# A change to a kernel

A Trainium2 kernel in raw Bass for eight cores. Each change is traced through the code before it is run; then its result is given, and at the end why.

## The inputs

From the reference program:

~~~python
D_MODEL = 2048
BATCH = 1
SEQ = 8192
DEPTH = 1
CHUNK = 128
A_HEADS = 8
A_HEAD_DIM = D_MODEL // A_HEADS
A_WIDTH = A_HEADS * A_HEAD_DIM
POOL_WINDOWS = (2, 4, 8, 16)
B_GROUPS = len(POOL_WINDOWS)
B_GROUP_DIM = D_MODEL // 8
B_WIDTH = B_GROUPS * B_GROUP_DIM
IN_COLS = 2 * A_WIDTH + B_WIDTH + 2 * D_MODEL
FFN_DIM = 5632
CONV_WIDTH = 3
N_MOD = 6
EPS = 1e-6
kernel_name = "hybrid_sgu_pool_convffn_block"
def setup_inputs(seed: int = 0) -> dict:
    key = jax.random.key(seed)
    ks = jax.random.split(key, 24)
    f32 = jnp.float32
    L, D = DEPTH, D_MODEL
    def nrm(k, shape, scale):
        return jax.random.normal(k, shape, f32) * scale
    def gain(k, shape):
        return 1.0 + 0.02 * jax.random.normal(k, shape, f32)
    return {
        "x": jax.random.normal(ks[0], (BATCH, SEQ, D), f32),
        "c": jax.random.normal(ks[1], (BATCH, D), f32),
        "w_ada": nrm(ks[2], (L, D, N_MOD * D), 0.5 * D ** -0.5),
        "b_ada": nrm(ks[3], (L, N_MOD * D), 0.01),
        "g_pre_mix": gain(ks[4], (L, D)),
        "g_post_mix": gain(ks[5], (L, D)),
        "w_in": nrm(ks[6], (L, D, IN_COLS), D ** -0.5),
        "ln_v_g": gain(ks[7], (L, A_WIDTH)),
        "ln_v_b": nrm(ks[8], (L, A_WIDTH), 0.01),
        "w_spatial": nrm(ks[9], (L, A_HEADS, CHUNK, CHUNK), CHUNK ** -0.5),
        "b_spatial": gain(ks[10], (L, A_HEADS, CHUNK)),
        "w_pool": nrm(ks[11], (L, B_GROUPS, B_GROUP_DIM, B_GROUP_DIM), B_GROUP_DIM ** -0.5),
        "pool_scale": gain(ks[12], (L, B_WIDTH)),
        "w_branch_a": nrm(ks[13], (L, A_WIDTH, D), A_WIDTH ** -0.5),
        "w_branch_b": nrm(ks[14], (L, B_WIDTH, D), B_WIDTH ** -0.5),
        "w_out": nrm(ks[15], (L, D, D), D ** -0.5),
        "g_pre_ffn": gain(ks[16], (L, D)),
        "g_post_ffn": gain(ks[17], (L, D)),
        "w_up": nrm(ks[18], (L, D, 2 * FFN_DIM), D ** -0.5),
        "conv_w": nrm(ks[19], (L, CONV_WIDTH, 2 * FFN_DIM), CONV_WIDTH ** -0.5),
        "conv_b": nrm(ks[20], (L, 2 * FFN_DIM), 0.01),
        "w_down": nrm(ks[21], (L, FFN_DIM, D), FFN_DIM ** -0.5),
    }
~~~

## The kernel

This version passes the check below. Parts that the changes do not touch are left out, as marked.

~~~python
import contextlib
import numpy as np
import concourse.bass as bass
import concourse.mybir as mybir
from concourse.bass_utils import run_bass_kernel_spmd
F32 = mybir.dt.float32
BF16 = mybir.dt.bfloat16
AF = mybir.ActivationFunctionType
ALU = mybir.AluOpType
AX = mybir.AxisListType
NCORE = 8
D = 2048
KC = 16
TOK = 1024
TM = 1152
NCH = 9
NE = 1026
FFN = 5632
NG = 4
GB = 11
EPS = 1e-6
POOL_WINDOWS = (2, 4, 8, 16)
V_GPM, V_GQM, V_GPF, V_GQF, V_PS, V_CW, V_CB = 0, 16, 32, 48, 64, 72, 72 + 264
NV = 72 + 264 + 88
UP_PCS = ((0, 512), (512, 512), (1024, 384))
def down_pcs(k):
    return ((0, 640), (640, 640), (1280, 640), (1920, 128)) if k == NG - 1 else ((0, 512), (512, 512), (1024, 512), (1536, 512))
# ... lines 28 to 38 left out
def weight_offsets():
    out = {}
    for name, blocks in weight_layout().items():
        off = 0
        for b in blocks:
            out[(name,) + b] = off
            off += 128 * b[1] * b[3]
        out[name] = off
    return out
class Plan:
    ENGS = ("pe", "act", "dve", "pool", "sp")
    def __init__(self):
        self.q = {e: [] for e in self.ENGS}
        self.cnt = {e: 0 for e in self.ENGS}
        self.waited = {e: {} for e in self.ENGS}
        self.semnames = list(self.ENGS)
    def new_sem(self, name):
        self.cnt[name] = 0
        self.semnames.append(name)
        return name
    def _waits(self, eng, deps):
        for d in deps:
            if d is None:
                continue
            s, v = d
            if v <= 0 or self.waited[eng].get(s, 0) >= v:
                continue
            self.waited[eng][s] = v
            self.q[eng].append(("w", s, v))
    def op(self, eng, fn, deps=(), signal=True):
        self._waits(eng, deps)
        if signal:
            self.cnt[eng] += 1
            self.q[eng].append(("o", fn, eng, 1))
            return (eng, self.cnt[eng])
        self.q[eng].append(("o", fn, None, 0))
        return None
    def dma(self, eng, fn, sem, deps=()):
        self._waits(eng, deps)
        self.cnt[sem] += 16
        self.q[eng].append(("o", fn, sem, 16))
        return (sem, self.cnt[sem])
    def wait(self, eng, deps):
        self._waits(eng, deps)
    def emit(self, block, sems):
        def run(engname, e):
            for it in self.q[engname]:
                if it[0] == "w":
                    e.wait_ge(sems[it[1]], it[2])
                else:
                    ins = it[1](e)
                    if it[2] is not None:
                        ins.then_inc(sems[it[2]], it[3])
# ... lines 92 to 97 left out
        if self.q["pool"]:
            block.gpsimd(lambda e: run("pool", e))
        if self.q["sp"]:
            block.sync(lambda e: run("sp", e))
DEBUG = False
def build_program():
    nc = bass.Bass("TRN2", target_bir_lowering=False)
    dbg = {}
    if DEBUG:
        for nm, n in (("dbg_h", 16 * 1152), ("dbg_vn", 9 * 2048), ("dbg_sg", 16 * 1026), ("dbg_mg", 16 * 1026), ("dbg_q", 8 * 1026)):
            dbg[nm] = nc.dram_tensor(nm, [128, n], BF16, kind="ExternalOutput").ap()
    def din(name, shape, dt=F32):
        return nc.dram_tensor(name, list(shape), dt, kind="ExternalInput").ap()
    xT = din("xT", [D, TM])
    c_col = din("c_col", [128, KC])
    b_ada_fm = din("b_ada_fm", [128, 96])
    vec_fm_d = din("vec_fm", [128, NV])
    ln_rows = din("ln_rows", [2, D])
    bs_exp_d = din("bs_exp", [1, 2048])
    wsT_d = din("wsT", [128, 8 * 128])
    tri_d = din("tri", [128, 128])
    poolA_d = din("poolA", [128, 16 * 128])
    wpool_d = din("wpool", [128, 4 * 2 * 256])
    hmask_d = din("hmask", [128, 1])
    w_off = weight_offsets()
    w_dram = {name: din(name, [w_off[name]]) for name in weight_layout()}
    w_ada, w_in, w_ba, w_bb, w_out, w_up, w_down = ("w_ada", "w_in", "w_branch_a", "w_branch_b", "w_out", "w_up", "w_down")
    outT = nc.dram_tensor("outT", [D, TOK], F32, kind="ExternalOutput").ap()
    P = Plan()
    P.new_sem("dbg")
    def dump(nm, src2d, deps):
        if DEBUG:
            P.dma("sp", lambda e: e.dma_start(out=dbg[nm][:, :], in_=src2d), "dbg", deps=deps)
    for s in ("ring0", "ring1", "ring2", "ring3", "ld", "ldp", "ld2s", "ld2h", "ldc", "xin", "st", "fin", "xp0", "xp1", "xp2"):
        P.new_sem(s)
    with contextlib.ExitStack() as es:
        def sb(name, shape, dt):
            return es.enter_context(nc.sbuf_tensor(name, list(shape), dt))
        R1 = sb("R1", [128, 34848], BF16)
        RC = sb("RC", [128, 16416], BF16)
        RD = sb("RD", [128, 18432], BF16)
        RING = sb("RING", [128, 3 * 8192], BF16)
        SC = sb("SC", [128, 4104], F32)
        ps = es.enter_context(nc.psum_tensor("ps", [128, 4096], F32))
        def bview(reg, off_b, nbytes, dt):
            a = reg[:, off_b // 2:(off_b + nbytes) // 2]
            return a if dt == BF16 else a.bitcast(F32)
        def v3(ap2, k):
            return ap2.rearrange("p (k n) -> p k n", k=k)
        gu = v3(bview(R1, 0, 32832, BF16), 16)
# ... lines 148 to 163 left out
        NACT = GB + 2
        actb = v3(bview(RD, 0, NACT * 2048, BF16), NACT)
        hT = v3(bview(RD, 0, 36864, BF16), 16)
        h2T = ya
# ... lines 168 to 170 left out
        mod_fm = sb("mod_fm", [128, 96], F32)
# ... lines 172 to 174 left out
        gs_m, ggm, gsf, ggf = (derived[:, 0:16], derived[:, 16:32], derived[:, 32:48], derived[:, 48:64])
        ccol = sb("ccol", [128, KC], F32)
        scb = sb("scb", [128, KC], BF16)
        epst = sb("epst", [128, 1], F32)
        hmask = sb("hmask_sb", [128, 1], F32)
# ... lines 180 to 186 left out
        def scv(off, n, dt=F32):
            a = SC[:, off:off + n]
            return a if dt == F32 else a.bitcast(BF16)
        sems = {n: es.enter_context(nc.semaphore(n)) for n in P.semnames}
# ... lines 191 to 193 left out
        def _load(spec, side=None, deps=()):
            w_ap, r0, nk, c0, ncols = spec
            if side is None:
                s = ring_order.pop(0)
                flat, sem, deps = ring_flat[s][:, 0:nk * ncols], "ring%d" % s, ring_free[s]
                ring_free[s] = []
            else:
                s, flat, sem = None, side_flat[side][:, 0:nk * ncols], "ring3"
            dst = flat.rearrange("p (k n) -> p k n", k=nk)
            off = w_off[(w_ap, r0, nk, c0, ncols)]
            src = w_dram[w_ap][off:off + 128 * nk * ncols].rearrange("(p n) -> p n", p=128)
            tok = P.dma("pool", lambda e: e.dma_start(out=flat, in_=src), sem, deps=deps)
            return s, dst, tok
        def load_piece(w_ap, r0, nk, c0, ncols):
            return _load((w_ap, r0, nk, c0, ncols))
        def free_slot(s, tok):
            ring_free[s] = [tok]
            ring_order.append(s)
        bank_free = [[] for _ in range(8)]
        blk_next = [0]
        tm_next = [0]
        def bank(b):
            return ps[:, b * 512:(b + 1) * 512]
        def alloc_blk():
            i = blk_next[0] % 2
            blk_next[0] += 1
            deps = bank_free[3 * i] + bank_free[3 * i + 1] + bank_free[3 * i + 2]
            return i, deps
        def blk_view(i, n):
            return ps[:, 3 * i * 512:(3 * i + 3) * 512].rearrange("p (k n) -> p k n", k=3)[:, :, 0:n]
        def set_blk_free(i, toks):
            for b in range(3):
                bank_free[3 * i + b] = list(toks)
        def alloc_tm():
            b = tm_next[0] % 6
            tm_next[0] += 1
            return b, bank_free[b]
        pe_hooks = []
        def fm_block(lhsTs, rhs_fn, pieces, deps, kdeps=None):
# ... lines 233 to 250 left out
        PCS_H = [(126, 342), (468, 342), (810, 342)]
        PCS_E = [(0, 342), (342, 342), (684, 342)]
        PCS_T = [(0, 512), (512, 512)]
        def all_ad():
            return [("act", P.cnt["act"]), ("dve", P.cnt["dve"]), ("pool", P.cnt["pool"])]
# ... lines 256 to 259 left out
        ldc_all = ("ldc", P.cnt["ldc"])
# ... lines 261 to 275 left out
        for kc in range(KC):
# ... lines 277 to 282 left out
        for kc in range(KC):
# ... lines 284 to 291 left out
            sq_free[b] = [stat_tok]
        def inv_rms(dst, src, deps):
            t_s = P.op("act", lambda e: e.activation(out=dst, in_=src, func=AF.Sqrt, bias=epst[:], scale=1.0), deps=list(deps) + [t_ms])
            return t_s, P.op("dve", lambda e: e.reciprocal(out=dst, in_=dst), deps=[t_s])
        t_s0, t_r0 = inv_rms(v3(rstd0, 3), blk_view(st_i, 384), [stat_tok])
        set_blk_free(st_i, [t_s0])
        mod_tok = [None] * 24
# ... lines 299 to 301 left out
        mod_turn = [None]
        def mod_piece(j):
            s, wt, t_w = load_piece(w_ada, 0, KC, j * 512, 512)
            tok = None
            for kc in range(KC):
                r = kc % 4
                tok = P.op("pe", lambda e, kc=kc, wt=wt, r=r: e.matmul(ps[32 * r:32 * r + 1, 3584:4096], lhsT=scb[:, kc:kc + 1], rhs=wt[:, kc, :],
                                                                       start=(kc < 4), stop=(kc >= KC - 4)),
                           deps=[t_w, t_sc, t_ones, mod_row_free[0]] if kc == 0 else (), signal=(kc == KC - 1))
            free_slot(s, tok)
            t_hi = P.op("dve", lambda e: e.tensor_copy(out=modhl[0][:], in_=ps[:, 3584:4096]), deps=[tok, mod_hl_free[0]])
            t_lo = P.op("dve", lambda e: e.tensor_tensor(out=modhl[1][:], in0=ps[:, 3584:4096], in1=modhl[0][:], op=ALU.subtract), deps=[t_hi])
            mod_row_free[0] = t_lo
            def turn():
                tok = None
                for q in range(4):
                    for i in range(2):
                        tok = P.op("pe", lambda e, q=q, i=i: e.matmul(ps[:, 3072 + q:3072 + q + 1], lhsT=modhl[i][:, q * 128:(q + 1) * 128],
                                                                      rhs=sel4[:, 0:1], start=(i == 0), stop=(i == 1)),
                                   deps=[t_lo, t_ones, mod_col_free[0]] + bank_free[6] if q + i == 0 else (), signal=(q + i == 4))
                mod_hl_free[0] = tok
                t_m = P.op("dve", lambda e, j=j: e.tensor_tensor(out=mod_fm[:, 4 * j:4 * j + 4], in0=ps[:, 3072:3076],
                                                                in1=bada[:, 4 * j:4 * j + 4], op=ALU.add), deps=[tok, ldc_all])
                mod_col_free[0] = t_m
                bank_free[6] = [t_m]
                bank_free[7] = [t_m]
                mod_tok[j] = t_m
            mod_turn[0] = turn
        def mod_finish():
            if mod_turn[0] is not None:
                t = mod_turn[0]
                mod_turn[0] = None
                t()
# ... lines 335 to 341 left out
        for kc in range(KC):
# ... lines 343 to 361 left out
        mod_queue = list(range(8, 24))
        mod_ctr = [0]
        def maybe_mod(every=2, limit=20):
            mod_ctr[0] += 1
            if mod_queue and mod_queue[0] < limit and mod_ctr[0] % every == 0:
                mod_piece(mod_queue.pop(0))
# ... lines 368 to 440 left out
        def evac_copy(i, out3, deps):
            k = evac_rr[0] % 2
            evac_rr[0] += 1
            if k == 0:
                t = P.op("act", lambda e: e.activation(out=out3, in_=blk_view(i, 342), func=AF.Copy), deps=deps)
            else:
                t = P.op("dve", lambda e: e.tensor_copy(out=out3, in_=blk_view(i, 342)), deps=deps)
            set_blk_free(i, [t])
            return t
# ... lines 450 to 571 left out
        hT_dead = st9["last_pe"]
        gates_done = all_ad()
        PN = 342
        t_ggm = P.op("dve", lambda e: e.tensor_tensor(out=ggm, in0=mod_fm[:, 32:48], in1=vec[:, V_GQM:V_GQM + 16], op=ALU.mult),
                     deps=[mod_tok[11], ldc_all])
        t_gsf = P.op("dve", lambda e: e.scalar_tensor_tensor(out=gsf, in0=mod_fm[:, 64:80], scalar=1.0, in1=vec[:, V_GPF:V_GPF + 16],
                                                             op0=ALU.add, op1=ALU.mult), deps=[mod_tok[19], ldc_all])
        def sc_bufs(off, n, count, dt):
            size = n // 2 if dt == BF16 else n
            return [SC[:, off + i * size:off + (i + 1) * size].bitcast(BF16) if dt == BF16 else SC[:, off + i * size:off + (i + 1) * size]
                    for i in range(count)]
        sqm = sc_bufs(0, PN, 4, BF16)
        sqx = sc_bufs(4 * 171, PN, 8, BF16)
        rstd_m, rstd_x = sc_bufs(12 * 171, PN, 2, F32)
        tf = sc_bufs(12 * 171 + 2 * PN, PN, 4, F32)
        sqm_free = [[] for _ in sqm]
        sqx_free = [[] for _ in sqx]
        tf_free = [[] for _ in tf]
        rstd_m_free = list(gates_done)
        rstd_x_free = list(gates_done)
        mix_buf = [part_f32[0], part_f32[2], part_f32[0]]
        x_buf = part_f32[1]
        part_free = {0: gates_done, 2: gates_done}
        x_free = gates_done
        x_tok = [None] * 3
        h2_tok = [None] * 3
        spill_tok = [None] * 3
        later = []
        def run_later(n):
            for _ in range(n):
                if later:
                    later.pop(0)()
        def load_x(t):
            for q in range(2):
                P.dma("sp", lambda e, q=q: e.dma_start(out=x_buf[:, q * 8:(q + 1) * 8, :],
                                                       in_=xT[q * 1024:(q + 1) * 1024, 126 + t * PN:126 + (t + 1) * PN].rearrange("(k p) n -> p k n", p=128)),
                      "xp%d" % t, deps=x_free)
            x_tok[t] = ("xp%d" % t, P.cnt["xp%d" % t])
        def mix_chain(t, m, t_stat):
            t_s, t_r = inv_rms(rstd_m, bank(6)[:, 0:PN], [t_stat, t_ggm] + rstd_m_free)
            bank_free[6] = [t_s]
            xm_tok = []
            state = {}
            def stat2(b, t_sq):
                def go():
                    tok = P.op("pe", lambda e: e.matmul(bank(7)[:, 0:PN], lhsT=ones_bf[:], rhs=sqx[b % 8], start=(b == 0), stop=(b == KC - 1)),
                               deps=[t_sq] + (bank_free[7] if b == 0 else []))
                    sqx_free[b % 8] = [tok]
                    state["tok"] = tok
                return go
            def chunk(b):
                t_a = P.op("dve", lambda e: e.scalar_tensor_tensor(out=m[:, b, :], in0=m[:, b, :], scalar=ggm[:, b:b + 1], in1=rstd_m,
                                                                   op0=ALU.mult, op1=ALU.mult), deps=[t_r])
                t_x = P.op("dve", lambda e: e.tensor_tensor(out=m[:, b, :], in0=m[:, b, :], in1=x_buf[:, b, :], op=ALU.add), deps=[t_a, x_tok[t]])
                xm_tok.append(t_x)
                rstd_m_free[:] = [t_a]
                t_sq = P.op("act", lambda e: e.activation(out=sqx[b % 8], in_=m[:, b, :], func=AF.Square), deps=[t_x] + sqx_free[b % 8])
                return stat2(b, t_sq)
            def spill(q):
                lo = 2 if t == 0 else 0
                return P.dma("sp", lambda e: e.dma_start(out=outT[q * 512:(q + 1) * 512, t * PN + lo - 2:(t + 1) * PN - 2].rearrange("(k p) n -> p k n", p=128),
                                                         in_=m[:, q * 4:(q + 1) * 4, lo:PN]), "st", deps=[xm_tok[-1]])
            def finish():
                t_s2, t_r2 = inv_rms(rstd_x, bank(7)[:, 0:PN], [state["tok"], t_gsf] + rstd_x_free)
                bank_free[7] = [t_s2]
                for b in range(KC):
                    f = b % 4
                    t_a = P.op("dve", lambda e, b=b, f=f: e.scalar_tensor_tensor(out=tf[f], in0=m[:, b, :], scalar=gsf[:, b:b + 1], in1=rstd_x,
                                                                                 op0=ALU.mult, op1=ALU.mult), deps=[t_r2] + tf_free[f])
                    t_h = P.op("act", lambda e, b=b, f=f: e.activation(out=h2T[:, t, b, :], in_=tf[f], func=AF.Identity,
                                                                       bias=mod_fm[:, 48 + b:49 + b], scale=1.0), deps=[t_a, mod_tok[15], part_pe[t]])
                    tf_free[f] = [t_h]
                    rstd_x_free[:] = [t_a]
                if t == 0:
                    t_h = P.op("dve", lambda e: e.tensor_scalar(out=h2T[:, 0, :, 0:2], in0=h2T[:, 0, :, 0:2], scalar1=hmask[:, 0:1], scalar2=None, op0=ALU.mult),
                               deps=[t_h, ldc_all])
                h2_tok[t] = t_h
                part_free[0 if t != 1 else 2] = [t_a, spill_tok[t]]
            def pair(b):
                def go():
                    gos = [chunk(b), chunk(b + 1)]
                    if b % 4 == 2:
                        spill_tok[t] = spill(b // 4)
                    if b == KC - 2:
                        x_free[:] = [xm_tok[-1]]
                        if t < 2:
                            load_x(t + 1)
                    pending.append(gos)
                return go
            pending = []
            def step(b):
                def go():
                    if b < KC:
                        pair(b)()
                    if len(pending) > (1 if b < KC else 0):
                        for g in pending.pop(0):
                            g()
                    if b >= KC and not pending:
                        finish()
                return go
            for b in range(0, KC + 2, 2):
                later.append(step(b))
        x_free = list(x_free)
        load_x(0)
        wo = []
        for g in range(4):
            spec = ("w_out", 0, KC, g * 512, 512)
            wo.append(load_piece(*spec) if g < 3 else _load(spec, "mix", [hT_dead]))
        part_pe = [None] * 3
        nev = [0]
        for t in range(3):
            m = mix_buf[t]
            mfree = list(part_free[0 if t != 1 else 2])
            prev = None
            for blk in range(KC):
                s, wt, t_w = wo[blk // 4]
                bl = blk % 4
                b, bdeps = alloc_tm()
                for kc in range(KC):
                    tok = P.op("pe", lambda e, b=b, kc=kc, wt=wt, bl=bl, t=t: e.matmul(bank(b)[:, 0:PN], lhsT=wt[:, kc, bl * 128:(bl + 1) * 128],
                                                                                      rhs=ya[:, t, kc, :], start=(kc == 0), stop=(kc == KC - 1)),
                               deps=[t_w, merged_ready] + bdeps if kc == 0 else (), signal=(kc == KC - 1))
                q = blk % 4
                if nev[0] % 2 == 0:
                    t_e = P.op("act", lambda e, b=b, blk=blk, m=m: e.activation(out=m[:, blk, :], in_=bank(b)[:, 0:PN], func=AF.Copy), deps=[tok] + mfree)
                else:
                    t_e = P.op("dve", lambda e, b=b, blk=blk, m=m: e.tensor_copy(out=m[:, blk, :], in_=bank(b)[:, 0:PN]), deps=[tok] + mfree)
                nev[0] += 1
                bank_free[b] = [t_e]
                t_sq = P.op("act", lambda e, blk=blk, m=m, q=q: e.activation(out=sqm[q], in_=m[:, blk, :], func=AF.Square),
                            deps=[t_e] + gates_done + sqm_free[q])
                def stat(blk=blk, q=q, t_sq=t_sq):
                    tk = P.op("pe", lambda e: e.matmul(bank(6)[:, 0:PN], lhsT=ones_bf[:], rhs=sqm[q], start=(blk == 0), stop=(blk == KC - 1)),
                              deps=[t_sq] + (bank_free[6] if blk == 0 else []))
                    sqm_free[q] = [tk]
                    return tk
                if prev is not None:
                    prev()
                prev = stat
                run_later(1)
                if t == 2 and bl == 3 and blk < 12:
                    free_slot(s, tok)
            part_pe[t] = tok
            if t < 2:
                last_stat = prev
                def start_chain(t=t, m=m, last_stat=last_stat):
                    mix_chain(t, m, last_stat())
                later.append(start_chain)
        mix_dead = tok
        last_stat = prev
        def start_chain_c():
            mix_chain(2, mix_buf[2], last_stat())
        later.append(start_chain_c)
        def ffn_up_specs(k, half):
            col_base = half * FFN + k * GB * 128
            return [("w_up", 0, KC, col_base + pc0, pn) for (pc0, pn) in UP_PCS]
        down_last = {}
        act_ready = {}
        def act_slot(k, m):
            return actb[:, (k * GB + m) % NACT, :]
        def act_deps(k, m):
            if k == 0:
                return [mix_dead]
            d = down_last.get(k - 1 if m >= 2 else k - 2)
            return [d if d is not None else mix_dead]
        def conv(half, k, m, raw, cbuf, t_raw, cb_free_toks, c0, n):
            mg = k * GB + m
            cwc = V_CW + (half * 44 + mg) * 3
            cbc = V_CB + half * 44 + mg
            dst = act_slot(k, m)[:, c0:c0 + n]
            t_c0 = P.op("act", lambda e: e.activation(out=cbuf, in_=raw[:, 2:n + 2], func=AF.Identity, bias=vec[:, cbc:cbc + 1], scale=vec[:, cwc + 2:cwc + 3]),
                        deps=[t_raw, ldc_all] + cb_free_toks)
            t_c1 = P.op("dve", lambda e: e.scalar_tensor_tensor(out=cbuf, in0=raw[:, 1:n + 1], scalar=vec[:, cwc + 1:cwc + 2], in1=cbuf,
                                                                op0=ALU.mult, op1=ALU.add), deps=[t_c0])
            t_c2 = P.op("dve", lambda e: e.scalar_tensor_tensor(out=cbuf, in0=raw[:, 0:n], scalar=vec[:, cwc:cwc + 1], in1=cbuf,
                                                                op0=ALU.mult, op1=ALU.add), deps=[t_c1])
            if half == 0:
                t_o = P.op("act", lambda e: e.activation(out=dst, in_=cbuf, func=AF.Gelu_apprx_tanh), deps=[t_c2] + act_deps(k, m))
            else:
                t_o = P.op("dve", lambda e: e.tensor_tensor(out=dst, in0=dst, in1=cbuf, op=ALU.mult), deps=[t_c2] + act_ready[(k, m)])
            return t_c2, t_o
        up0 = [load_piece(*sp_) for sp_ in ffn_up_specs(0, 0)]
        up0_blocks = [(up0[p], bl) for p in range(3) for bl in range(UP_PCS[p][1] // 128)]
        NAB = 2 * PN
        rawAB = [bview(R1, 43776 + i * 2736, 2736, F32) for i in range(2)]
        cbAB = [bview(R1, 43776 + 5472 + i * 2728, 2728, F32) for i in range(2)]
        rawC = [bview(R1, 43776 + 10928 + i * 1376, 1376, F32) for i in range(2)]
        cbC = [bview(R1, 43776 + 13680 + i * 1368, 1368, F32) for i in range(2)]
        ctail = bview(R1, 43776 + 16416, 8 * GB, F32).rearrange("p (m n) -> p m n", n=2)
        raw_free = [[], []]
        cbf = [[], []]
        tail_tok = [None] * GB
        b_done = None
        for m in range(GB):
            (s, wt, t_w), bl = up0_blocks[m]
            i, bdeps = alloc_blk()
            first = True
            if m:
                run_later(1)
            for kc in range(KC):
                for t in range(2):
                    last = kc == KC - 1 and t == 1
                    tok = P.op("pe", lambda e, i=i, t=t, kc=kc, wt=wt, bl=bl: e.matmul(bank(3 * i + t)[:, 0:PN], lhsT=wt[:, kc, bl * 128:(bl + 1) * 128],
                                                                                      rhs=h2T[:, t, kc, :], start=(kc == 0), stop=(kc == KC - 1)),
                               deps=([t_w, h2_tok[0], h2_tok[1]] + bdeps) if first else (), signal=last)
                    first = False
            run_later(1)
            b = m % 2
            t_st = P.op("act", lambda e, i=i, b=b: e.activation(out=v3(rawAB[b], 2), in_=blk_view(i, PN)[:, 0:2, :], func=AF.Copy),
                        deps=[tok] + raw_free[b] + part_free[2])
            set_blk_free(i, [t_st])
            tail_tok[m] = P.op("dve", lambda e, b=b, m=m: e.tensor_copy(out=ctail[:, m, :], in_=rawAB[b][:, NAB - 2:NAB]), deps=[t_st] + part_free[2])
            t_c2, t_o = conv(0, 0, m, rawAB[b], cbAB[b], t_st, cbf[b], 0, NAB - 2)
            raw_free[b] = [t_c2]
            cbf[b] = [t_o]
            act_ready[(0, m)] = [t_o]
        while later:
            run_later(1)
        raw_free = [[], []]
        cbf = [[], []]
        for m in range(GB):
            (s, wt, t_w), bl = up0_blocks[m]
            bk, bdeps = alloc_tm()
            for kc in range(KC):
                tok = P.op("pe", lambda e, bk=bk, kc=kc, wt=wt, bl=bl: e.matmul(bank(bk)[:, 0:PN], lhsT=wt[:, kc, bl * 128:(bl + 1) * 128],
                                                                               rhs=h2T[:, 2, kc, :], start=(kc == 0), stop=(kc == KC - 1)),
                           deps=[t_w, h2_tok[2]] + bdeps if kc == 0 else (), signal=(kc == KC - 1))
            b = m % 2
            t_hd = P.op("dve", lambda e, b=b, m=m: e.tensor_copy(out=rawC[b][:, 0:2], in_=ctail[:, m, :]), deps=[tail_tok[m]] + raw_free[b])
            t_st = P.op("act", lambda e, bk=bk, b=b: e.activation(out=rawC[b][:, 2:PN + 2], in_=bank(bk)[:, 0:PN], func=AF.Copy),
                        deps=[tok, t_hd] + raw_free[b])
            bank_free[bk] = [t_st]
            t_c2, t_o = conv(0, 0, m, rawC[b], cbC[b], t_st, cbf[b], NAB - 2, PN)
            raw_free[b] = [t_c2]
            cbf[b] = [t_o]
# ... lines 807 to 815 left out
        nblk = [0]
        def up_block(k, half, m, wt, t_w, bl):
            i, tok = fm_block([wt[:, kc, bl * 128:(bl + 1) * 128] for kc in range(KC)],
                              lambda kc, c0, n: h2T[:, c0 // PN, kc, :], PCS_E, [t_w])
            b = nblk[0] % 2
            nblk[0] += 1
            t_st = P.op("act", lambda e: e.activation(out=v3(stg[b], 3), in_=blk_view(i, PN), func=AF.Copy), deps=[tok] + stg_free[b])
            set_blk_free(i, [t_st])
            t_c2, t_o = conv(half, k, m, stg[b], cb[b], t_st, cb_free[b], 0, TOK)
            stg_free[b] = [t_c2]
            cb_free[b] = [t_o]
            act_ready[(k, m)] = [t_o]
            return tok
        y_ready = [None] * KC
        held = None
        for k in range(NG):
            for half in (0, 1):
# ... lines 833 to 835 left out
                for p, sp_ in enumerate(ffn_up_specs(k, half)):
                    if held is not None:
                        s, wt, t_w = held
                        held = None
                        bl0 = 1
                        m = 1
                    else:
                        s, wt, t_w = load_piece(*sp_)
                        bl0 = 0
                    for bl in range(bl0, sp_[4] // 128):
                        tok = up_block(k, half, m, wt, t_w, bl)
                        m += 1
                    free_slot(s, tok)
            if k < NG - 1:
                held = load_piece(*ffn_up_specs(k + 1, 0)[0])
                up_block(k + 1, 0, 0, held[1], held[2], 0)
                for q, (c0, n) in enumerate(down_pcs(k)):
                    s, wt, t_w = load_piece("w_down", k * GB, GB, c0, n)
                    for ob in range(n // 128):
                        o = c0 // 128 + ob
                        i, tok = fm_block([wt[:, kc, ob * 128:(ob + 1) * 128] for kc in range(GB)],
                                          lambda kc, c0, n, k=k: act_slot(k, kc)[:, c0:c0 + n], PCS_T, [t_w],
                                          kdeps=[act_ready[(k, kc)][-1] for kc in range(GB)])
                        src = ps[:, 3 * i * 512:(3 * i + 2) * 512]
                        if k == 0:
                            if o % 2:
                                t_y = P.op("dve", lambda e, o=o, src=src: e.tensor_copy(out=yT[:, o, :], in_=src), deps=[tok, spill_all] + first_done)
                            else:
                                t_y = P.op("act", lambda e, o=o, src=src: e.activation(out=yT[:, o, :], in_=src, func=AF.Copy), deps=[tok, spill_all] + first_done)
                        else:
                            t_y = P.op("dve", lambda e, o=o, src=src: e.tensor_tensor(out=yT[:, o, :], in0=src, in1=yT[:, o, :], op=ALU.add),
                                       deps=[tok, y_ready[o]])
                        set_blk_free(i, [t_y])
                        y_ready[o] = t_y
                    free_slot(s, tok)
                    if mod_queue and (q == 0 or (k == 0 and q == 2)):
                        mod_piece(mod_queue.pop(0))
                down_last[k] = tok
        k = NG - 1
        t_ggf = P.op("dve", lambda e: e.tensor_tensor(out=ggf, in0=mod_fm[:, 80:96], in1=vec[:, V_GQF:V_GQF + 16], op=ALU.mult),
                     deps=[mod_tok[23], ldc_all])
        wd = []
        for j, (c0, n) in enumerate(down_pcs(k)):
            spec = ("w_down", k * GB, GB, c0, n)
            wd.append(load_piece(*spec) if j < 3 else _load(spec, "down", [mix_dead]))
        up_done = all_ad()
        sqy = [SC[:, i * 256:(i + 1) * 256].bitcast(BF16) for i in range(4)]
        sqy_free = [list(up_done) for _ in range(4)]
        rstd_y = [SC[:, 1024:1536], SC[:, 1536:1792], SC[:, 1792:2048]]
        fin_q = []
        P.op("act", lambda e: e.activation(out=rstd_y[0][:, 0:1], in_=epst[:], func=AF.Sqrt), deps=up_done)
        def finish_part(j, c0, n, t_stat):
            t_s, t_r = inv_rms(rstd_y[j][:, 0:n], bank(6 + j % 2)[:, 0:n], [t_stat, t_ggf] + up_done)
            bank_free[6 + j % 2] = [t_s]
            def one(o):
                def go():
                    t_a = P.op("dve", lambda e: e.scalar_tensor_tensor(out=yT[:, o, c0:c0 + n], in0=yT[:, o, c0:c0 + n], scalar=ggf[:, o:o + 1],
                                                                       in1=rstd_y[j][:, 0:n], op0=ALU.mult, op1=ALU.mult), deps=[t_r])
                    if o % 4 == 3:
                        P.dma("pool", lambda e: e.dma_start(out=outT[(o - 3) * 128:(o + 1) * 128, c0:c0 + n].rearrange("(k p) n -> p k n", p=128),
                                                            in_=yT[:, o - 3:o + 1, c0:c0 + n], accum_op=ALU.add), "fin", deps=[t_a, spill_all])
                return go
            for o in range(KC):
                fin_q.append(one(o))
        parts = ((0, 512), (512, 256), (768, 256))
        stat_q = []
        nsq = [0]
        for j, (c0, n) in enumerate(parts):
            for o in range(KC):
                pc = min(o // 5, 3)
                s, wt, t_w = wd[pc]
                ob = o - 5 * pc
                bk, bdeps = alloc_tm()
                for kc in range(GB):
                    tok = P.op("pe", lambda e, bk=bk, kc=kc, wt=wt, ob=ob, c0=c0, n=n: e.matmul(bank(bk)[:, 0:n], lhsT=wt[:, kc, ob * 128:(ob + 1) * 128],
                                                                                                rhs=act_slot(NG - 1, kc)[:, c0:c0 + n], start=(kc == 0), stop=(kc == GB - 1)),
                               deps=([t_w] + bdeps if kc == 0 else []) + act_ready[(k, kc)], signal=(kc == GB - 1))
# ... lines 913 to 917 left out
                t_sq = P.op("act", lambda e, o=o, q=q, c0=c0, n=n: e.activation(out=sqy[q][:, 0:n], in_=yT[:, o, c0:c0 + n], func=AF.Square),
                            deps=[t_y] + sqy_free[q])
                def stat(j=j, c0=c0, n=n, o=o, q=q, t_sq=t_sq):
                    tk = P.op("pe", lambda e: e.matmul(bank(6 + j % 2)[:, 0:n], lhsT=ones_bf[:], rhs=sqy[q][:, 0:n], start=(o == 0), stop=(o == KC - 1)),
                              deps=[t_sq] + (bank_free[6 + j % 2] if o == 0 else []))
                    sqy_free[q] = [tk]
                    if o == KC - 1:
                        finish_part(j, c0, n, tk)
# ... lines 926 to 933 left out
        while fin_q:
            fin_q.pop(0)()
        P.wait("sp", [("fin", P.cnt["fin"])])
        if DEBUG:
            P.wait("sp", [("dbg", P.cnt["dbg"])])
        P.emit(block, sems)
    return nc
_NC_CACHE = {}
def _pool_mats(first_core):
    A = np.zeros((4, 4, 128, 128), np.float32)
    for gi, win in enumerate(POOL_WINDOWS):
        for t in range(128):
            for j in range(t - win + 1, t + 1):
                if j >= 0:
                    A[2, gi, j, t] += 1.0 / win
                else:
                    A[3, gi, 128 + j, t] += 1.0 / win
            A[2, gi, t, t] -= 1.0
            cnt = min(t + 1, win)
            for j in range(max(0, t - win + 1), t + 1):
                A[0, gi, j, t] += 1.0 / cnt
            A[0, gi, t, t] -= 1.0
    if not first_core:
        A[0] = A[2]
        A[1] = A[3]
    return np.ascontiguousarray(A.transpose(2, 0, 1, 3).reshape(128, 16 * 128))
def kernel(x, c, w_ada, b_ada, g_pre_mix, g_post_mix, w_in, ln_v_g, ln_v_b, w_spatial, b_spatial,
# ... lines 961 to 964 left out
    S = x.shape[1]
    assert S == NCORE * TOK
    def fm(v, nblk):
        return np.asarray(v, f).reshape(nblk, 128).T
# ... lines 969 to 977 left out
    common = {
# ... lines 979 to 984 left out
        "tri": np.ascontiguousarray(np.triu(np.ones((128, 128), f))),
        "wpool": np.ascontiguousarray(np.asarray(w_pool[0], f).reshape(4, 2, 128, 256).transpose(2, 0, 1, 3).reshape(128, 2048)),
    }
    weights = {"w_ada": w_ada, "w_in": w_in, "w_branch_a": w_branch_a, "w_branch_b": w_branch_b, "w_out": w_out, "w_up": w_up, "w_down": w_down}
    for name, blocks in weight_layout().items():
        w = np.asarray(weights[name][0], f)
        common[name] = np.concatenate([
            w[r0 * 128:(r0 + nk) * 128, c0:c0 + n].reshape(nk, 128, n).transpose(1, 0, 2).reshape(-1)
            for (r0, nk, c0, n) in blocks])
    in_maps = []
    for core in range(NCORE):
        m = dict(common)
        m["xT"] = np.ascontiguousarray(xpad[core * TOK:core * TOK + TM].T)
        m["poolA"] = _pool_mats(core == 0)
        m["hmask"] = np.full((128, 1), 0.0 if core == 0 else 1.0, f)
        in_maps.append(m)
    if "nc" not in _NC_CACHE:
        _NC_CACHE["nc"] = build_program()
    res = run_bass_kernel_spmd(_NC_CACHE["nc"], in_maps, core_ids=list(range(NCORE)))
    if DEBUG:
        _NC_CACHE["dbg"] = [{k: np.asarray(v) for k, v in r.items() if k.startswith("dbg_")} for r in res.results]
    outs = [np.asarray(r["outT"], f) for r in res.results]
    full = np.concatenate(outs, axis=1).T
    return np.ascontiguousarray(full[None], f)
~~~

## The check

Each version is built for the chip and then run in the instruction-level simulator with its race detector on. The run must end, and the outputs must be finite and agree with the reference within bounds. A version can fail by a data race, a semaphore race, a deadlock, NaN or inf, wrong values, a read of memory that it has not written, or a refusal by the build. The simulator fills memory that was never written with NaN and refuses most reads of bytes that still belong to an earlier tile. The race detector takes semaphore waits and drains, with what follows from them, as order. Queue order serves between TensorE's matmuls and transposes, except in the row-tile case below; on another engine it does not order a compute instruction's write after an earlier compute instruction's read, whatever the distance. It also counts as data races, when nothing orders them, two engines on one PSUM bank and 32-partition quadrant, reads included; two matmuls from different row tiles of one tiling mode into one bank and quadrant; and two Pool instructions in which different Q7 cores both read or both write the same 16 partitions, the cores being counted from each operand's start partition. A wait on an engine's compute instruction covers its earlier compute instructions. Most reads of SBUF or PSUM bytes last written under another tensor's name are refused, padding included.

## Change 1, to the kernel above

~~~diff
--- before.py
+++ after.py
@@ -109,6 +109,7 @@
     def din(name, shape, dt=F32):
         return nc.dram_tensor(name, list(shape), dt, kind="ExternalInput").ap()
     xT = din("xT", [D, TM])
+    xP = din("xP", [3, 128, 16 * 342])
     c_col = din("c_col", [128, KC])
     b_ada_fm = din("b_ada_fm", [128, 96])
     vec_fm_d = din("vec_fm", [128, NV])
@@ -202,7 +203,7 @@
             dst = flat.rearrange("p (k n) -> p k n", k=nk)
             off = w_off[(w_ap, r0, nk, c0, ncols)]
             src = w_dram[w_ap][off:off + 128 * nk * ncols].rearrange("(p n) -> p n", p=128)
-            tok = P.dma("pool", lambda e: e.dma_start(out=flat, in_=src), sem, deps=deps)
+            tok = P.dma("pool", lambda e: e.dma_start(out=flat, in_=src, max_dma_last_dim=4096), sem, deps=deps)
             return s, dst, tok
         def load_piece(w_ap, r0, nk, c0, ncols):
             return _load((w_ap, r0, nk, c0, ncols))
@@ -582,13 +583,18 @@
                     for i in range(count)]
         sqm = sc_bufs(0, PN, 4, BF16)
         sqx = sc_bufs(4 * 171, PN, 8, BF16)
-        rstd_m, rstd_x = sc_bufs(12 * 171, PN, 2, F32)
-        tf = sc_bufs(12 * 171 + 2 * PN, PN, 4, F32)
+        tf = sc_bufs(12 * 171, PN, 4, F32)
+        rstd_m, rstd_x = bank(4)[:, 0:PN], bank(5)[:, 0:PN]
         sqm_free = [[] for _ in sqm]
         sqx_free = [[] for _ in sqx]
         tf_free = [[] for _ in tf]
-        rstd_m_free = list(gates_done)
-        rstd_x_free = list(gates_done)
+        rstd_m_free = gates_done + bank_free[4]
+        rstd_x_free = gates_done + bank_free[5]
+        mid_next = [0]
+        def alloc_mid():
+            b = mid_next[0] % 4
+            mid_next[0] += 1
+            return b, bank_free[b]
         mix_buf = [part_f32[0], part_f32[2], part_f32[0]]
         x_buf = part_f32[1]
         part_free = {0: gates_done, 2: gates_done}
@@ -603,15 +609,20 @@
                     later.pop(0)()
         def load_x(t):
             for q in range(2):
-                P.dma("sp", lambda e, q=q: e.dma_start(out=x_buf[:, q * 8:(q + 1) * 8, :],
-                                                       in_=xT[q * 1024:(q + 1) * 1024, 126 + t * PN:126 + (t + 1) * PN].rearrange("(k p) n -> p k n", p=128)),
+                P.dma("sp", lambda e, q=q: e.dma_start(out=x_buf[:, q * 8:(q + 1) * 8, :].rearrange("p k n -> p (k n)"),
+                                                       in_=xP[t, :, q * 8 * PN:(q + 1) * 8 * PN]),
                       "xp%d" % t, deps=x_free)
             x_tok[t] = ("xp%d" % t, P.cnt["xp%d" % t])
-        def mix_chain(t, m, t_stat):
-            t_s, t_r = inv_rms(rstd_m, bank(6)[:, 0:PN], [t_stat, t_ggm] + rstd_m_free)
-            bank_free[6] = [t_s]
+        def mix_chain(t, m, get_stat):
             xm_tok = []
             state = {}
+            pending = []
+            def root():
+                state["s"] = P.op("act", lambda e: e.activation(out=rstd_m, in_=bank(6)[:, 0:PN], func=AF.Sqrt, bias=epst[:], scale=1.0),
+                                  deps=[get_stat(), t_ggm] + rstd_m_free)
+                bank_free[6] = [state["s"]]
+            def invert():
+                state["r"] = P.op("dve", lambda e: e.reciprocal(out=rstd_m, in_=rstd_m), deps=[state["s"]])
             def stat2(b, t_sq):
                 def go():
                     tok = P.op("pe", lambda e: e.matmul(bank(7)[:, 0:PN], lhsT=ones_bf[:], rhs=sqx[b % 8], start=(b == 0), stop=(b == KC - 1)),
@@ -621,56 +632,57 @@
                 return go
             def chunk(b):
                 t_a = P.op("dve", lambda e: e.scalar_tensor_tensor(out=m[:, b, :], in0=m[:, b, :], scalar=ggm[:, b:b + 1], in1=rstd_m,
-                                                                   op0=ALU.mult, op1=ALU.mult), deps=[t_r])
-                t_x = P.op("dve", lambda e: e.tensor_tensor(out=m[:, b, :], in0=m[:, b, :], in1=x_buf[:, b, :], op=ALU.add), deps=[t_a, x_tok[t]])
+                                                                   op0=ALU.mult, op1=ALU.mult), deps=[state["r"]])
+                rstd_m_free[:] = [t_a]
+                t_x = P.op("pool", lambda e: e.tensor_tensor(out=m[:, b, :], in0=m[:, b, :], in1=x_buf[:, b, :], op=ALU.add), deps=[t_a, x_tok[t]])
                 xm_tok.append(t_x)
-                rstd_m_free[:] = [t_a]
                 t_sq = P.op("act", lambda e: e.activation(out=sqx[b % 8], in_=m[:, b, :], func=AF.Square), deps=[t_x] + sqx_free[b % 8])
-                return stat2(b, t_sq)
+                pending.append(stat2(b, t_sq))
             def spill(q):
                 lo = 2 if t == 0 else 0
                 return P.dma("sp", lambda e: e.dma_start(out=outT[q * 512:(q + 1) * 512, t * PN + lo - 2:(t + 1) * PN - 2].rearrange("(k p) n -> p k n", p=128),
                                                          in_=m[:, q * 4:(q + 1) * 4, lo:PN]), "st", deps=[xm_tok[-1]])
-            def finish():
-                t_s2, t_r2 = inv_rms(rstd_x, bank(7)[:, 0:PN], [state["tok"], t_gsf] + rstd_x_free)
-                bank_free[7] = [t_s2]
-                for b in range(KC):
-                    f = b % 4
-                    t_a = P.op("dve", lambda e, b=b, f=f: e.scalar_tensor_tensor(out=tf[f], in0=m[:, b, :], scalar=gsf[:, b:b + 1], in1=rstd_x,
-                                                                                 op0=ALU.mult, op1=ALU.mult), deps=[t_r2] + tf_free[f])
-                    t_h = P.op("act", lambda e, b=b, f=f: e.activation(out=h2T[:, t, b, :], in_=tf[f], func=AF.Identity,
-                                                                       bias=mod_fm[:, 48 + b:49 + b], scale=1.0), deps=[t_a, mod_tok[15], part_pe[t]])
-                    tf_free[f] = [t_h]
-                    rstd_x_free[:] = [t_a]
-                if t == 0:
-                    t_h = P.op("dve", lambda e: e.tensor_scalar(out=h2T[:, 0, :, 0:2], in0=h2T[:, 0, :, 0:2], scalar1=hmask[:, 0:1], scalar2=None, op0=ALU.mult),
-                               deps=[t_h, ldc_all])
-                h2_tok[t] = t_h
-                part_free[0 if t != 1 else 2] = [t_a, spill_tok[t]]
             def pair(b):
                 def go():
-                    gos = [chunk(b), chunk(b + 1)]
+                    chunk(b)
+                    chunk(b + 1)
                     if b % 4 == 2:
                         spill_tok[t] = spill(b // 4)
                     if b == KC - 2:
                         x_free[:] = [xm_tok[-1]]
                         if t < 2:
                             load_x(t + 1)
-                    pending.append(gos)
+                    while len(pending) > 4:
+                        pending.pop(0)()
                 return go
-            pending = []
-            def step(b):
+            def drain():
+                for g in pending[:2]:
+                    g()
+                del pending[:2]
+            def root2():
+                state["s2"] = P.op("act", lambda e: e.activation(out=rstd_x, in_=bank(7)[:, 0:PN], func=AF.Sqrt, bias=epst[:], scale=1.0),
+                                   deps=[state["tok"], t_gsf] + rstd_x_free)
+                bank_free[7] = [state["s2"]]
+            def invert2():
+                state["r2"] = P.op("dve", lambda e: e.reciprocal(out=rstd_x, in_=rstd_x), deps=[state["s2"]])
+            def norm(b0):
                 def go():
-                    if b < KC:
-                        pair(b)()
-                    if len(pending) > (1 if b < KC else 0):
-                        for g in pending.pop(0):
-                            g()
-                    if b >= KC and not pending:
-                        finish()
+                    for b in range(b0, b0 + 4):
+                        f = b % 4
+                        t_a = P.op("dve", lambda e, b=b, f=f: e.scalar_tensor_tensor(out=tf[f], in0=m[:, b, :], scalar=gsf[:, b:b + 1], in1=rstd_x,
+                                                                                     op0=ALU.mult, op1=ALU.mult), deps=[state["r2"]] + tf_free[f])
+                        t_h = P.op("act", lambda e, b=b, f=f: e.activation(out=h2T[:, t, b, :], in_=tf[f], func=AF.Identity,
+                                                                           bias=mod_fm[:, 48 + b:49 + b], scale=1.0), deps=[t_a, mod_tok[15], part_pe[t]])
+                        tf_free[f] = [t_h]
+                        rstd_x_free[:] = [t_a]
+                    if b0 == KC - 4:
+                        if t == 0:
+                            t_h = P.op("dve", lambda e: e.tensor_scalar(out=h2T[:, 0, :, 0:2], in0=h2T[:, 0, :, 0:2], scalar1=hmask[:, 0:1], scalar2=None, op0=ALU.mult),
+                                       deps=[t_h, ldc_all])
+                        h2_tok[t] = t_h
+                        part_free[0 if t != 1 else 2] = [t_a, spill_tok[t]]
                 return go
-            for b in range(0, KC + 2, 2):
-                later.append(step(b))
+            later.extend([root, invert] + [pair(b) for b in range(0, KC, 2)] + [drain, drain, root2, invert2] + [norm(b) for b in range(0, KC, 4)])
         x_free = list(x_free)
         load_x(0)
         wo = []
@@ -686,7 +698,7 @@
             for blk in range(KC):
                 s, wt, t_w = wo[blk // 4]
                 bl = blk % 4
-                b, bdeps = alloc_tm()
+                b, bdeps = alloc_mid()
                 for kc in range(KC):
                     tok = P.op("pe", lambda e, b=b, kc=kc, wt=wt, bl=bl, t=t: e.matmul(bank(b)[:, 0:PN], lhsT=wt[:, kc, bl * 128:(bl + 1) * 128],
                                                                                       rhs=ya[:, t, kc, :], start=(kc == 0), stop=(kc == KC - 1)),
@@ -713,15 +725,9 @@
                     free_slot(s, tok)
             part_pe[t] = tok
             if t < 2:
-                last_stat = prev
-                def start_chain(t=t, m=m, last_stat=last_stat):
-                    mix_chain(t, m, last_stat())
-                later.append(start_chain)
+                mix_chain(t, m, prev)
         mix_dead = tok
-        last_stat = prev
-        def start_chain_c():
-            mix_chain(2, mix_buf[2], last_stat())
-        later.append(start_chain_c)
+        mix_chain(2, mix_buf[2], prev)
         def ffn_up_specs(k, half):
             col_base = half * FFN + k * GB * 128
             return [("w_up", 0, KC, col_base + pc0, pn) for (pc0, pn) in UP_PCS]
@@ -764,22 +770,24 @@
         b_done = None
         for m in range(GB):
             (s, wt, t_w), bl = up0_blocks[m]
-            i, bdeps = alloc_blk()
+            b0 = 2 * (m % 2)
+            bdeps = bank_free[b0] + bank_free[b0 + 1]
             first = True
             if m:
                 run_later(1)
             for kc in range(KC):
                 for t in range(2):
                     last = kc == KC - 1 and t == 1
-                    tok = P.op("pe", lambda e, i=i, t=t, kc=kc, wt=wt, bl=bl: e.matmul(bank(3 * i + t)[:, 0:PN], lhsT=wt[:, kc, bl * 128:(bl + 1) * 128],
+                    tok = P.op("pe", lambda e, b0=b0, t=t, kc=kc, wt=wt, bl=bl: e.matmul(bank(b0 + t)[:, 0:PN], lhsT=wt[:, kc, bl * 128:(bl + 1) * 128],
                                                                                       rhs=h2T[:, t, kc, :], start=(kc == 0), stop=(kc == KC - 1)),
                                deps=([t_w, h2_tok[0], h2_tok[1]] + bdeps) if first else (), signal=last)
                     first = False
             run_later(1)
             b = m % 2
-            t_st = P.op("act", lambda e, i=i, b=b: e.activation(out=v3(rawAB[b], 2), in_=blk_view(i, PN)[:, 0:2, :], func=AF.Copy),
+            t_st = P.op("act", lambda e, b0=b0, b=b: e.activation(out=v3(rawAB[b], 2), in_=v3(ps[:, b0 * 512:(b0 + 2) * 512], 2)[:, :, 0:PN], func=AF.Copy),
                         deps=[tok] + raw_free[b] + part_free[2])
-            set_blk_free(i, [t_st])
+            bank_free[b0] = [t_st]
+            bank_free[b0 + 1] = [t_st]
             tail_tok[m] = P.op("dve", lambda e, b=b, m=m: e.tensor_copy(out=ctail[:, m, :], in_=rawAB[b][:, NAB - 2:NAB]), deps=[t_st] + part_free[2])
             t_c2, t_o = conv(0, 0, m, rawAB[b], cbAB[b], t_st, cbf[b], 0, NAB - 2)
             raw_free[b] = [t_c2]
@@ -787,11 +795,12 @@
             act_ready[(0, m)] = [t_o]
         while later:
             run_later(1)
+        bank_free[4], bank_free[5] = list(rstd_m_free), list(rstd_x_free)
         raw_free = [[], []]
         cbf = [[], []]
         for m in range(GB):
             (s, wt, t_w), bl = up0_blocks[m]
-            bk, bdeps = alloc_tm()
+            bk, bdeps = alloc_mid()
             for kc in range(KC):
                 tok = P.op("pe", lambda e, bk=bk, kc=kc, wt=wt, bl=bl: e.matmul(bank(bk)[:, 0:PN], lhsT=wt[:, kc, bl * 128:(bl + 1) * 128],
                                                                                rhs=h2T[:, 2, kc, :], start=(kc == 0), stop=(kc == KC - 1)),
@@ -846,6 +855,8 @@
                         tok = up_block(k, half, m, wt, t_w, bl)
                         m += 1
                     free_slot(s, tok)
+                    if mod_queue and p == 0:
+                        mod_piece(mod_queue.pop(0))
             if k < NG - 1:
                 held = load_piece(*ffn_up_specs(k + 1, 0)[0])
                 up_block(k + 1, 0, 0, held[1], held[2], 0)
@@ -868,8 +879,6 @@
                         set_blk_free(i, [t_y])
                         y_ready[o] = t_y
                     free_slot(s, tok)
-                    if mod_queue and (q == 0 or (k == 0 and q == 2)):
-                        mod_piece(mod_queue.pop(0))
                 down_last[k] = tok
         k = NG - 1
         t_ggf = P.op("dve", lambda e: e.tensor_tensor(out=ggf, in0=mod_fm[:, 80:96], in1=vec[:, V_GQF:V_GQF + 16], op=ALU.mult),
@@ -885,16 +894,22 @@
         fin_q = []
         P.op("act", lambda e: e.activation(out=rstd_y[0][:, 0:1], in_=epst[:], func=AF.Sqrt), deps=up_done)
         def finish_part(j, c0, n, t_stat):
-            t_s, t_r = inv_rms(rstd_y[j][:, 0:n], bank(6 + j % 2)[:, 0:n], [t_stat, t_ggf] + up_done)
+            t_s = P.op("act", lambda e: e.activation(out=rstd_y[j][:, 0:n], in_=bank(6 + j % 2)[:, 0:n], func=AF.Sqrt, bias=epst[:], scale=1.0),
+                       deps=[t_stat, t_ggf] + up_done)
             bank_free[6 + j % 2] = [t_s]
+            t_r = []
+            def invert():
+                t_r.append(P.op("dve", lambda e: e.reciprocal(out=rstd_y[j][:, 0:n], in_=rstd_y[j][:, 0:n]), deps=[t_s]))
             def one(o):
                 def go():
                     t_a = P.op("dve", lambda e: e.scalar_tensor_tensor(out=yT[:, o, c0:c0 + n], in0=yT[:, o, c0:c0 + n], scalar=ggf[:, o:o + 1],
-                                                                       in1=rstd_y[j][:, 0:n], op0=ALU.mult, op1=ALU.mult), deps=[t_r])
+                                                                       in1=rstd_y[j][:, 0:n], op0=ALU.mult, op1=ALU.mult), deps=t_r)
                     if o % 4 == 3:
                         P.dma("pool", lambda e: e.dma_start(out=outT[(o - 3) * 128:(o + 1) * 128, c0:c0 + n].rearrange("(k p) n -> p k n", p=128),
                                                             in_=yT[:, o - 3:o + 1, c0:c0 + n], accum_op=ALU.add), "fin", deps=[t_a, spill_all])
                 return go
+            fin_q.append(lambda: None)
+            fin_q.append(invert)
             for o in range(KC):
                 fin_q.append(one(o))
         parts = ((0, 512), (512, 256), (768, 256))
@@ -995,6 +1010,7 @@
     for core in range(NCORE):
         m = dict(common)
         m["xT"] = np.ascontiguousarray(xpad[core * TOK:core * TOK + TM].T)
+        m["xP"] = np.ascontiguousarray(m["xT"][:, 126:].reshape(16, 128, 3, 342).transpose(2, 1, 0, 3).reshape(3, 128, 16 * 342))
         m["poolA"] = _pool_mats(core == 0)
         m["hmask"] = np.full((128, 1), 0.0 if core == 0 else 1.0, f)
         in_maps.append(m)
~~~

### Trace

1. The diff in order.
   - `xP` [3, 128, 5472] is a new input, filled on the host from `xT[:, 126:]`.
   - `_load` gains `max_dma_last_dim=4096`.
   - `rstd_m` and `rstd_x` move from SC to PSUM banks 4 and 5. `tf` moves to SC 2052.
   - `alloc_mid` rotates over banks 0-3.
   - `load_x` reads `xP`.
   - `mix_chain` takes `get_stat` and is cut into more `later` entries. Its residual add moves to Pool.
   - The w_out loop uses `alloc_mid` and calls `mix_chain` directly.
   - The first FFN loop uses bank pairs 0/1 and 2/3. The tail loop uses `alloc_mid`, and `bank_free[4]`, `bank_free[5]` are set before it.
   - `mod_piece` moves to the up pieces.
   - `finish_part` postpones its reciprocal.

2. `xP` layout. Columns 126 to 1151 number 1026 = 3·342. Reshape (16,128,3,342) with transpose (2,1,0,3) gives [t, p, k·342+n]. Half q starts at q·8·342, matching k = 8q to 8q+7. The values are the same as before. SC ends at 2052 + 4·342 = 3420, below 4104.

3. Operand legality. `rstd_m` is fp32 in PSUM. The DVE `scalar_tensor_tensor` has `m` in SBUF and one PSUM tensor input, within the Trainium skill's limit in "PSUM — Partial Sum Buffer" of one PSUM tensor input. The Pool add touches `m` and `x_buf`, both SBUF. Whether the builder takes `max_dma_last_dim` is not shown by the printed lines.

4. Bank 4 by itself. `root` (ACT) writes it after `rstd_m_free`, `invert` waits for `state["s"]`, and every `chunk` waits for `state["r"]` and leaves `rstd_m_free[:] = [t_a]`. The next root waits for that. The matmuls of this phase use banks 0-3 only, so banks 4 and 5 are closed until `bank_free[4], bank_free[5]` are handed back.

5. The Pool add. `t_x` waits for `t_a` and `x_tok[t]`; the square and the spill wait for `t_x`. `x_free[:] = [xm_tok[-1]]` is the last Pool token, covering earlier Pool reads of `x_buf`. These edges hold.

6. Length of one chain in `later`: root, invert (2), pairs for b = 0,2,...,14 (8), drain twice (2), root2, invert2 (2), norm for 0,4,8,12 (4). The total is 18. Before the change it was one start plus nine steps, 10. The w_out loop calls `run_later(1)` once per `blk`, 16 times per t. Does a chain finish within one t?

7. Run t = 1. At the end of t = 0, `later` holds 18 entries. blk 0 pops root, blk 1 invert, blk 2 to 9 the pairs, blk 10 and 11 the drains, blk 12 root2, blk 13 invert2, blk 14 norm(0), blk 15 norm(4). norm(8) and norm(12) remain. Chain 1 is appended behind them.

8. Start of t = 2. `m` is `mix_buf[2]`, which is `part_f32[0]`, the same buffer as chain 0. `mfree = list(part_free[0 if t != 1 else 2])` is evaluated here. `part_free[0] = [t_a, spill_tok[0]]` is assigned only in norm(12), not yet run. So `mfree` still equals `gates_done`.

9. Consequence at t = 2, blk 0. `nev` is 32, even, so ACT writes `m[:, 0, :]` with deps `[tok] + mfree`. Chain 0's `spill(0)`, on the sync queue, reads `m[:, 0:4, 2:342]` and increments "st". Does anything else make ACT, or a predecessor of this write, wait for "st"?
   - The PE token of blk 0 depends on weights, `merged_ready` and `bank_free[0]`, an evacuation of t = 1.
   - `load_x(1)` and its Pool adds depend on `x_free`, a Pool token, and on "xp1"; neither counts "st". The sync queue issues it after the spills, but no engine has waited for "xp1" at this write: the Pool adds that wait for it belong to chain 1 and are planned later.
   - The only printed carrier of `spill_tok[0]` in this phase is the `part_free` entry that was read too early.

   The DMA read of `m` and the ACT overwrite are therefore unordered. The DVE read in norm(0) is covered, since ACT's `t_h` waited for its `t_a`; the spill is not.

10. Bank 6 in the same passage. t = 2, blk 0 pops norm(8). At blk 1, `prev()` issues the statistic matmul of t = 2, blk 0, with `start=True`, after `bank_free[6]`, which is still chain 0's root. At blk 2, `prev()` adds blk 1, and only then does root of chain 1 call `get_stat()`, the t = 1, blk 15 matmul with `start=False`. Chain 1's root reads blocks 0 and 1 of t = 2 plus block 15 of t = 1, because the earlier start overwrote the t = 1 sum. Values are wrong.

11. Ordering on bank 6. At blk 3, `prev()` issues the statistic of blk 2, whose deps are `[t_sq]` alone. That square was queued on ACT before chain 1's root. The bank 3 dependency of blk 3's matmuls is the DVE evacuation of t = 1, blk 15, older still. So PE writes bank 6 without waiting for root's ACT read of bank 6, on the same quadrants. This is a second race, a PSUM conflict.

12. Start of the FFN. During t = 2, 16 pops take norm(8), norm(12) and 14 of chain 1, leaving its four norms; chain 2 adds 18, making 22. For m = 0 no pop comes before the matmuls, so `h2_tok[1]` is None and `_waits` skips it. The PE reads `h2T[:, 1, ...]` while chain 1's norms, issued later, write it with only `part_pe[1]` as guard for the PE. That is stale `ya` data and another race. `part_free[2]` is likewise stale at m = 0, guarding `rawAB`. The 21 pops of this loop leave one entry for `while later`, so `h2_tok[2]` is set before the tail loop.

13. Remaining places. The AB bank pairs free both banks with `t_st`. In `finish_part`, `fin_q` holds `invert` ahead of every `one(o)`, and `deps=t_r` is the list it fills, so the reciprocal is ordered. `mod_piece` at p == 0 offers at most two turns per k; lines 833 to 835 are left out, but nothing printed lets this hide the faults above.

14. Weighing. The chain has 18 entries against 16 pops, so tokens are read before they are set. First met is the evacuation at t = 2, blk 0 over `spill(0)`'s source, then bank 6 PE against ACT, then `h2T[:, 1]`. All come from missing edges, so they hold on every schedule. Wrong values would also follow but are compared only after the run, while the race detector acts during it. No wait cycle appears, and a build refusal has only the DMA argument as its unshown chance. The forecast is a data race.

Verdict before the run: it fails with a data race (chance of passing: 2 in 100).

### Result

The version failed with a data race.

~~~text
RaceCondition: Single-core race (core 0)
WRITE(R1) without proper synchronization with prior op READ(R1) that updates st to 16, but this WRITE only waited on st >= 0. The prior op is SDMA packets on HWDGE queue of SP (qSPDynamicHW) engines 0,1,2,3,4,5,6,7,8,9,10,11,12,13,14,15 (#28 on engine 0).
Prior Instruction I-16027 :  SP DMACopy out=[dt.float32@outT_set:[[1024, 128], [131072, 4], [1, 340]]] in=[dt.float32@R1_set+2:[[17424, 128], [342, 4], [1, 340]]] queue=qSPDynamicHW mode=Copy oob_is_err=True cce_op=AluOpType.bypass single_packet=False ant_dge_precooked=True  update:S[st]+=16
Current Instruction I-13291 : ACT Activation out=[dt.float32@R1_set:[[17424, 128], [1, 342]]] in=[dt.float32@ps_set:[[4096, 128], [1, 342]], 0, 1, 0] func=ActivationFunctionType.Copy  update:S[act]++1
Prior Instruction Traceback:
  File
~~~

## Trying a fix

Steps 6 to 9 found this fault. The prior read I-16027 is chain 0's `spill(0)` (4 blocks, 340 columns, `st` to 16); the current write I-13291 is ACT's copy into `m[:, 0, :]` at t = 2, with `st` >= 0. The printed traceback is cut after "File". The 18 entries need 18 pops per t.

~~~diff
--- before.py
+++ after.py
@@ -721,5 +721,5 @@
                     prev()
                 prev = stat
-                run_later(1)
+                run_later(2 if blk >= KC - 2 else 1)
                 if t == 2 and bl == 3 and blk < 12:
                     free_slot(s, tok)
~~~

Blocks 14 and 15 each pop two norms, so all 18 entries end within one t. `part_free`, `h2_tok[1]` and the bank 6 root are then set before their readers; this also closes steps 10 to 12. Chain 1 spills only after the waits for `st` >= 64. The FFN loop's 21 pops cover chain 2. The remaining risk is a fault in the moved `mod_piece` or the postponed final reciprocal, both beside left-out lines. Chance of passing: 87 in 100.

The patched version passed the check.

The pass confirms that 18 pops per t run `norm(12)` before the next `mfree` is copied; the patched version was not run on a chip. The patch cures the fault and keeps the whole change, but gives up some spreading: blocks 14 and 15 each take two norms. Joining entries until a chain has no more than 16 would also serve. The forecast's doubts over `mod_piece` and the final reciprocal did not materialise.

## Why change 1 failed

The deciding rule comes from the code: a token counts when Python copies it into a dependency list, so a later assignment to `part_free[0]` adds no wait to a write already planned. The Trainium skill, in "DMA: Bandwidth & Descriptors", adds that the ordering of a DMA is its completion semaphore. Before the change 10 entries against 16 pops protected these lines.

A chip therefore lacks the order too; whether bytes would change in this pair is not run. The same late chain also gives a wrong bank 6 sum in program order, which would harm a chip.

The trace in hindsight. The forecast before the change was run was right, and steps 6 to 9, which decide it, hold. The recount agrees: 2 norms left at the start of t = 2, then 4 + 18 = 22 entries against 21 pops. Step 4 is too wide where it says that the matmuls of this phase use banks 0-3 only: the statistic matmuls write banks 6 and 7. No matmul of the phase uses banks 4 or 5, so its conclusion stands.

The second faults of steps 10 to 12, on bank 6, on `h2T[:, 1, ...]` and on the stale `part_free[2]`, are not in the patched version, since chains 0 and 1 each end within the 18 pops of the following t, and chain 2 within the 21 pops of the first FFN loop. The failing run stopped before reporting them. The doubt of step 3 over `max_dma_last_dim=4096` is settled: the build took it. Step 13 rested partly on left-out lines 833 to 835, and the `rawAB` overlap in step 12 on left-out buffer definitions.

To carry over. When a change splits deferred work into more queue entries, count entries against pops per trip and check that every token is assigned before the Python line that copies it into a dependency list.
